# A change to a kernel

A Trainium2 kernel in Tile. Each change is traced through the code before it is run; then its result is given, and at the end why.

## The inputs

From the reference program:

~~~python
D_MODEL = 1024
BATCH = 1
SEQ = 1024
DEPTH = 2
N_MIXERS = 2
N_MLSTM_LAYERS = (DEPTH + 1) // 2
N_CONV_LAYERS = DEPTH // 2
MLSTM_INNER = 2 * D_MODEL
MLSTM_HEADS = 4
MLSTM_HEAD_DIM = MLSTM_INNER // MLSTM_HEADS
QKV_BLOCK = 4
MLSTM_CONV = 4
CHUNK = 64
CONF_KERNEL = 31
D_FF = 2816
FFN_CONV = 3
EPS = 1e-6
kernel_name = "hybrid_mlstm_conformer_convffn_adaln"
_first_inputs = setup_inputs
_narrow_inputs = setup_inputs
~~~

The reference program's inputs, by name, type and shape:

~~~text
x: float32 [1, 1024, 1024]
c: float32 [1, 1024]
ada_w: float32 [2, 1024, 6144]
ada_b: float32 [2, 6144]
norm_mix_g: float32 [2, 1024]
norm_ffn_g: float32 [2, 1024]
final_g: float32 [1024]
mlstm_w_up: float32 [1, 1024, 4096]
mlstm_conv_w: float32 [1, 4, 2048]
mlstm_conv_b: float32 [1, 2048]
mlstm_wq: float32 [1, 512, 4, 4]
mlstm_wk: float32 [1, 512, 4, 4]
mlstm_wv: float32 [1, 512, 4, 4]
mlstm_w_if: float32 [1, 6144, 8]
mlstm_b_if: float32 [1, 8]
mlstm_ln_w: float32 [1, 2048]
mlstm_skip: float32 [1, 2048]
mlstm_w_down: float32 [1, 2048, 1024]
conf_w_pw1: float32 [1, 1024, 2048]
conf_b_pw1: float32 [1, 2048]
conf_dw_w: float32 [1, 31, 1024]
conf_dw_b: float32 [1, 1024]
conf_ln_g: float32 [1, 1024]
conf_ln_b: float32 [1, 1024]
conf_w_pw2: float32 [1, 1024, 1024]
conf_b_pw2: float32 [1, 1024]
ffn_w_up: float32 [2, 1024, 5632]
ffn_conv_w: float32 [2, 3, 5632]
ffn_conv_b: float32 [2, 5632]
ffn_w_down: float32 [2, 2816, 1024]
~~~

## The kernel

This version passes the check below. Parts that the changes do not touch are left out, as marked.

~~~python
from contextlib import ExitStack
from itertools import chain
import concourse.bass as bass
import concourse.tile as tile
from concourse import mybir
from concourse._compat import with_exitstack
F32 = mybir.dt.float32
F32R = mybir.dt.float32r
AF = mybir.ActivationFunctionType
ALU = mybir.AluOpType
PSUM = bass.MemoryType.PSUM
DRAM = bass.MemoryType.DRAM
P = 128
D = 1024
S = 1024
DEPTH = 2
KB = D // P
HS = 512
NHALF = S // HS
INNER = 2048
IB = INNER // P
HEADS = 4
CB = IB // HEADS
DH = INNER // HEADS
NJ = S // P
FF = 2816
FB = FF // P
MK = 4
CK = 31
FK = 3
# ... lines 31 to 66 left out
PE_HALF = (6, 7)
PARTS = 6
# ... lines 69 to 72 left out
def trunk(ctx, tc, a):
    nc = tc.nc
    v, sc, gp, pe = nc.vector, nc.scalar, nc.gpsimd, nc.tensor
    dma = nc.sync.dma_start
    main = ctx.enter_context(tc.tile_pool(name="main", bufs=1))
    hpool = ctx.enter_context(tc.tile_pool(name="hpool", bufs=16))
    wpool = ctx.enter_context(tc.tile_pool(name="wpool", bufs=3))
    tpool = ctx.enter_context(tc.tile_pool(name="tpool", bufs=4))
    psum = ctx.enter_context(tc.tile_pool(name="psum", bufs=8, space=PSUM))
    dpool = ctx.enter_context(tc.tile_pool(name="dpool", bufs=1, space=DRAM))
    def phase(name, bufs=1, side=None):
        return tc.tile_pool(name=name, bufs=bufs, side=side, reuse_waits="tile")
    uid = [0]
    def nm(s):
        uid[0] += 1
        return f"{s}_{uid[0]}"
    def ps(shape=(P, HS)):
        return psum.tile(list(shape), F32, tag="ps", name=nm("ps"), padded_shape=[P, HS])
    def t512(dt=F32, tag="t512"):
        return tpool.tile([P, HS], dt, tag=tag, name=nm(tag))
    par = main.tile([P, NPAR], F32, name="par")
    dma(par, a["par"])
    def pv(name, *idx):
        o, w = PAR[name]
        i = 0
        dims = {
            "ada_b": (DEPTH, 48),
            "gmix": (DEPTH, KB),
            "gffn": (DEPTH, KB),
            "mcw": (MK, IB),
            "fcw": (DEPTH, FK, 2 * FB),
            "fcb": (DEPTH, 2 * FB),
            "dww": (CK, KB),
        }.get(name, (w,))
        for n, k in zip(dims, idx):
            i = i * n + k
        left = 1
        for n in dims[len(idx):]:
            left *= n
            i *= n
        return par[:, o + i : o + i + left]
# ... lines 114 to 127 left out
    ada_ = []
    def raw_tile(pool=wpool, bufs=3):
        return pool.tile([P, 1024], F32, tag="raw", name=nm("raw"), bufs=bufs)
    def ada_block(layer, b):
        crep, pool, bufs = ada_
        w = pool.tile([P, D], F32, tag="ada", name=nm("ada"), bufs=bufs)
        dma(w, a["ada"][layer, b])
        v.scalar_tensor_tensor(w, w, 1.0, crep, ALU.mult, ALU.mult, accum_out=mod[:, layer, b : b + 1])
        v.tensor_tensor(mod[:, layer, b : b + 1], mod[:, layer, b : b + 1], pv("ada_b", layer, b), ALU.add)
    def scale_of(layer, which, k0, k1):
        g = pv("gmix" if which == 0 else "gffn", layer)
        b = 24 * which + 8
        v.scalar_tensor_tensor(
            sclA[:, layer, which, k0:k1], mod[:, layer, b + k0 : b + k1], 1.0, g[:, k0:k1], ALU.add, ALU.mult
        )
    def ada_part(layer, part):
        for k in range(KB):
            ada_block(layer, 8 * part + k)
        if part in (1, 4):
            scale_of(layer, part // 3, 0, KB)
# ... lines 148 to 161 stand in the diff
    PASS = ((0, 0), (0, 1), (1, 0))
    def proj_k(o, w, acts, k, nk):
        tiles, n = w
        t, c = tiles[k // n], k % n * P
        for n, (i, j) in enumerate(PASS):
            pe.matmul(
                o,
# ... lines 169 to 180 left out
        sc.activation(r, total, AF.Sqrt, scale=1.0 / D, bias=epst)
        v.reciprocal(r, r)
        return r
    def operand(pool):
        return pool.tile([P, 2, HS], F32R, tag="h", name=nm("h"))
    def htile():
# ... lines 187 to 189 left out
    class Norm:
        PARTS = HALVES
        def __init__(self, x, layer, which):
            self.x, self.layer, self.which = x, layer, which
            self.acts = [[], []]
            self.r = [None] * len(self.PARTS)
            self.squared = [0] * len(self.PARTS)
        def affine(self, k):
            layer, which = self.layer, self.which
            b = 24 * which + k
            return sclA[:, layer, which, k : k + 1], mod[:, layer, b : b + 1]
        def square(self, h, k):
            c0, c1 = self.PARTS[h]
# ... lines 203 to 211 left out
        def stats(self, h):
            if self.r[h] is None:
                for k in range(self.squared[h], KB):
                    self.square(h, k)
                c0, c1 = self.PARTS[h]
# ... lines 217 to 229 left out
    class FfnNorm(Norm):
        def __init__(self, layer):
            super().__init__(x_[0], layer, 1)
            self.spill = dpool.tile([P, KB, S], F32, name=nm("x_d"))
# ... lines 234 to 280 left out
    class FinalNorm(Norm):
        PARTS = LAST
        def __init__(self):
            super().__init__(x_[0], 0, 0)
        def square(self, h, k):
            super().square(h, k)
            c0, c1 = self.PARTS[h]
            xs = self.x[:, k, c0:c1]
            sc.activation(xs, xs, AF.Identity, scale=pv("gfin")[:, k : k + 1])
        def apply(self, h, k):
            c0, c1 = self.PARTS[h]
# ... lines 292 to 296 left out
    def follow(make):
        def step(h, m):
            if (h, m) == (0, 0):
                norms.append(make())
            norm = norms[-1]
            if h == 0:
                return
            if m == 0:
                for k in range(norm.squared[h - 1], KB):
                    norm.square(h - 1, k)
            elif m == 1:
                norm.stats(h - 1)
            if m:
                for k in range(norm.squared[h], m + 1):
                    norm.square(h, k)
            if 1 <= m <= KB // 2:
                norm.apply(h - 1, 2 * m - 2)
                norm.apply(h - 1, 2 * m - 1)
        return step
    class Ready:
        def __init__(self, make, then):
            self.acts = [[], []]
            self.make, self.then = make, then
# ... lines 320 to 324 left out
    class Weights:
        def __init__(self, srcs):
            self.srcs = list(srcs)
            self.tiles = []
        def load(self, n, **kw):
            while len(self.tiles) < min(n, len(self.srcs)):
                self.tiles.append(load_weight(self.srcs[len(self.tiles)], **kw))
        def get(self, i):
            self.load(i + 2)
            return self.tiles[i]
    SKEW = 3
    def up_stream(ws, src, n, lead=3, both=False):
        ws.load(lead)
        first = [ws.tiles[i] for i in range(lead)]
# ... lines 339 to 377 left out
    def conv_tile(pool, nk):
        u = pool.tile([P, nk - 1 + S], F32, tag="u", name=nm("u"), bufs=3)
        gp.memset(u[:, : nk - 1], 0.0)
        return u
    def causal_conv(pool, u, o, h, taps, bias, nk, bufs):
        c0 = h * HS
        sc.copy(u[:, nk - 1 + c0 : nk - 1 + c0 + HS], o)
        c = pool.tile([P, HS], F32, tag="c", name=nm("c"), bufs=bufs)
        sc.activation(c, o, AF.Identity, scale=taps[nk - 1], bias=bias)
        for i in range(nk - 2, -1, -1):
            v.scalar_tensor_tensor(c, u[:, i + c0 : i + c0 + HS], taps[i], c, ALU.mult, ALU.add)
        return c
# ... lines 390 to 403 stand in the diff
                pe.matmul(
                    o,
                    w[:, i, k * P : (k + 1) * P],
# ... lines 407 to 456 stand in the diff
            self.p_d, self.hx = p_d, hx
            self.free, self.places, self.right = [], [{}], [None]
        def take(self):
            pool = self.free.pop(0)
            return operand(pool), pool
        def add(self, n=-1):
            self.places.append({name: [] for name in self.FORMS})
            self.right.append({name: [] for name in self.FORMS})
        def release(self, name):
            self.free += self.places[-2].pop(name)
            right = self.right[-1]
            while len(self.free) >= len(self.FORMS) and len(right["t4"]) < CHUNK // 2:
                self.forms(CHUNK * (len(self.right) - 2) + 2 * len(right["t4"]))
        def forms(self, j):
# ... lines 471 to 473 left out
            b11, b12, b21, b22 = (r[i][:, h * HS : (h + 1) * HS] for i in range(2) for h in range(2))
            def form(name, src):
                t, place = self.take()
                split(src, t[:, 0], t[:, 1])
                self.right[-1][name].append(t)
                self.places[-1][name].append(place)
# ... lines 480 to 492 left out
    HALF = KB // 2
    CHUNK = 8
    REST = FB - 2 * CHUNK
    def ffn(layer, normed, following, side, other):
        p_d = [dpool.tile([P, S], F32, name=nm("p_d")) for _ in range(FB)]
        with ExitStack() as es_h:
            hx = es_h.enter_context(phase(nm("hx"), 3 * HALF, side=side))
            ops = Operands(p_d, hx)
            with ExitStack() as es_u:
                ux = es_u.enter_context(phase(nm("ux"), side=side))
                down = ffn_up(layer, normed, p_d, hx, ux, es_u, other, ops)
            open_x(other)
            for k in range(KB):
# ... lines 506 to 544 stand in the diff
        at = lambda k, h: x[:, k, h * HS : (h + 1) * HS]
        for name in ("t1", "t3", "b22", "t2", "t4"):
            right[name] = []
        def form(name, src, take):
            t = take()
            split(src, t[:, 0], t[:, 1])
            right[name].append(t)
        def sub(out, p, q):
            v.tensor_tensor(out, p, q, ALU.subtract)
        def group(n):
            for k in range(HALF):
                if n == 0:
                    normed.plain(1, k)
                    sub(at(k, 0), at(k, 1), at(k, 0))
                    form("t1", at(k, 0), near)
                elif n == 1:
                    normed.plain(1, HALF + k)
                    sub(at(k, 1), at(HALF + k, 1), at(k, 1))
                    form("t3", at(k, 1), near)
                elif n == 2:
                    form("b22", at(HALF + k, 1), far)
                    sub(at(HALF + k, 1), at(HALF + k, 1), at(k, 0))
                    form("t2", at(HALF + k, 1), far)
                elif n == 3:
# ... lines 569 to 664 stand in the diff
    def ffn_down(layer, forms, p_d, ops, following, other):
        x = x_[0]
# ... lines 667 to 673 stand in the diff
                r = raw_tile()[:, :HS]
                dma(r, p_d[j][:, h * HS : (h + 1) * HS])
                t, _ = ops.take()
                split(r, t[:, 0], t[:, 1])
                acts[h].append(t)
            ws = Weights([a["fdownP"][layer, m] for m in range(KB)])
            place = lambda: ops.take()[0]
            lead = 3
            for c in range(2):
                right = ops.right[-1]
                if c == 0:
                    ops.add()
                s = Seven(forms, right, CHUNK // 2)
                s.banks[:4] = [ps() for _ in range(4)]
                for k in range(CHUNK // 2):
                    for q in range(4):
                        w, b = PRODUCTS[q]
                        t = getattr(s.forms, w)
                        for y, (i, z) in enumerate(PASS):
                            pe.matmul(
                                s.banks[q],
                                t[:, i, k * P : (k + 1) * P],
                                right[b][k][:, z, :],
                                start=k == 0 and y == 0,
                                stop=k == CHUNK // 2 - 1 and y == 2,
                            )
# ... lines 700 to 744 stand in the diff
                for i in range(lead):
                    proj_k(os[i], ws.tiles[i], acts[0], k, REST)
            for h, (c0, c1) in enumerate(LAST if layer == DEPTH - 1 else HALVES):
                for m in range(KB):
                    ws.load(m + 3, take=place)
                    w = ws.tiles[m]
                    at = c0 % HS
                    o = os[m] if not h and m < lead else proj(w, [t[:, :, at : at + c1 - c0] for t in acts[c0 // HS]])
                    residual(o, gate(m), m, c0)
                    following(h, m)
                    if not h and m >= 1 and len(acts[1]) < REST:
                        last(1)
    def mlstm(normed, x0, keep, k1, es1, es_x0):
        xc_d = [dpool.tile([P, S], F32, name=f"xc_d{j}") for j in range(IB)]
        sz_d = [dpool.tile([P, S], F32, name=f"sz_d{j}") for j in range(IB)]
        hn_d = [dpool.tile([P, S], F32, name=f"hn_d{j}") for j in range(IB)]
        v_d = [dpool.tile([NJ, P, DH], F32, name=f"v_d{h}") for h in range(HEADS)]
        rows_d = dpool.tile([2, HEADS, S], F32, name="rows_d")
        if True:
            m4 = keep.tile([P, 2, IB, 4], F32, name="m4")
            biases = keep.tile([P, HEADS, NJ, NJ], F32, name="biases")
            vmean = keep.tile([P, HEADS, NJ], F32, name="vmean")
            mask4 = cv("mask4")
            g2 = k1.tile([P, IB, 9], F32, name="g2")
            g1r = k1.tile([P, 2, IB, 8], F32R, name="g1r")
            gst = [k1.tile([P, P], F32R, name=f"gst{i}") for i in range(2)]
            for g in gst:
                gp.memset(g.bitcast(F32), 0.0)
            grow = k1.tile([16, S], F32, name="grow")
# ... lines 774 to 780 stand in the diff
            with phase("m0", 1) as mp:
                wxt = mp.tile([P, IB * 4 * 4 + 3 * IB * 8 * 4], F32, name="wxt")
                dma(wxt, a["wx"])
                wkx = wxt[:, : IB * 16].rearrange("p (j i o) -> p j i o", j=IB, i=4)
                wif = [
                    wxt[:, IB * 16 + n * IB * 32 : IB * 16 + (n + 1) * IB * 32].rearrange(
                        "p (j g o) -> p j g o", j=IB, g=8
# ... lines 788 to 790 left out
                wq = pv("wq").rearrange("p (j o) -> p j o", j=IB)
                wv = pv("wv").rearrange("p (j o) -> p j o", j=IB)
# ... lines 793 to 798 left out
                g1 = mp.tile([P, IB, 8], F32, name="g1", bufs=1)
# ... lines 800 to 816 left out
            with ExitStack() as es_z:
                es_u = ExitStack()
                mp = es_u.enter_context(phase("m1", 2))
# ... lines 820 to 865 left out
                right = {}
                def form(name, p, q, take, engine):
                    right[name] = []
                    for x, y in zip(right[p], right[q]):
                        t = take()
                        d, lo = t512(), t[:, 1]
                        v.tensor_tensor(d, x[:, 0].bitcast(F32), y[:, 0].bitcast(F32), ALU.subtract)
                        engine.tensor_tensor(lo, x[:, 1].bitcast(F32), y[:, 1].bitcast(F32), ALU.subtract)
                        v.tensor_tensor(d, d, lo.bitcast(F32), ALU.add)
                        split(d, t[:, 0], t[:, 1])
                        right[name].append(t)
# ... lines 877 to 882 left out
                for i, h, o in stream:
# ... lines 884 to 887 left out
                    taps = [pv("mcw", t, i) for t in range(MK)]
# ... lines 889 to 891 left out
                    xr = mp.tile([P, 2, HS], F32R, tag="xr", name=nm("xr"), bufs=4)
                    split(xc, xr[:, 0], xr[:, 1])
                    xrs[i].append(xr)
                    if h == NHALF - 1:
                        dma(xc_d[i], xcs[i])
                        adas(ADAX)
                        if i:
                            post(i - 1, us.pop(i - 1), xcs.pop(i - 1), xrs.pop(i - 1))
                        if i == T1_AT:
                            right.update(b11=B[0][:HALF], b21=B[0][HALF:], b12=B[1][:HALF], b22=B[1][HALF:])
                            zt = es_z.enter_context(phase("zt", HALF, side="right"))
# ... lines 903 to 954 stand in the diff
                tp = es_z.enter_context(phase("z3", 2 * HALF))
# ... lines 956 to 962 stand in the diff
                    for J in range(NJ):
                        pe.matmul(
                            og[:, J * 8 : (J + 1) * 8],
                            grow[:, J * P : (J + 1) * P],
                            cv("sel16")[:16],
                            start=True,
                            stop=True,
# ... lines 970 to 978 left out
                    R = HEADS * NJ
# ... lines 980 to 1031 left out
                    kt = gpool.tile([1, HEADS, NJ * NJ], F32, name="kt", bufs=1)
                    v.memset(kt, 0.0)
                    for d in range(1, NJ):
                        n = NJ - d
                        step = NJ + 1
                        dst = kt[:, :, d : d + step * (n - 1) + 1 : step]
                        src = kt[:, :, d - 1 : d - 1 + step * (n - 1) + 1 : step]
# ... lines 1039 to 1048 left out
                    at = gpool.tile([P, R], F32, name="gat", bufs=1)
                    oa = ps()
                    pe.transpose(oa[:, :R], A, ident[:R, :R])
                    v.tensor_copy(at, oa[:, :R])
                    v.tensor_tensor(
                        biases.rearrange("p h i j -> p (h i) j"),
                        ok[:, : HEADS * NJ * NJ].rearrange("p (r j) -> p r j", j=NJ),
                        at.rearrange("p (r u) -> p r u", u=1).broadcast_to([P, R, NJ]),
                        ALU.add,
                    )
                far = lambda: operand(tp)
# ... lines 1060 to 1097 stand in the diff
                scale_of(1, 0, 0, KB)
                scale_of(1, 1, 0, KB)
            es1.close()
            with phase("m2", 2) as mp, phase("m2w", 2) as wp:
                spilled = (hn_d, xc_d, sz_d)
                early = {}
                def tail(n):
                    early[n, 0] = gated(n, 0, spilled, htile())
                    early[n, 1] = gated(n, 1, spilled, htile())
                finish = attention(mp, wp, xc_d, v_d, hn_d, rows_d, m4, biases, vmean, tail)
# ... lines 1108 to 1114 stand in the diff
    def attention(mp, wp, xc_d, v_d, hn_d, rows_d, m4, biases, vmean, tail):
        mask4 = cv("mask4")
        nJ = HS // P
        heads, units = {}, {}
        def load_keys(hd):
            xr, ms = [], []
            for cc in range(CB):
                j = hd * CB + cc
                m = mp.tile([P, 2, P], F32R, tag="ms", name=nm("ms"), bufs=4)
                for i in range(2):
                    gp.tensor_tensor(
# ... lines 1126 to 1130 left out
                ms.append(m)
                r = raw_tile()
                dma(r, xc_d[j])
                ts = [htile() for _ in range(NHALF)]
                for h, t in enumerate(ts):
                    split(r[:, h * HS : (h + 1) * HS], t[:, 0], t[:, 1])
                xr.append(ts)
            heads[hd] = [xr, ms, None]
        def load_values(hd):
            vr = []
            for I2 in range(NJ // 2):
# ... lines 1142 to 1150 stand in the diff
                    vr.append(t)
            heads[hd][2] = vr
        def queries(hd, hf):
            xr, ms, _ = heads[hd]
            c0 = hf * HS
            mr = mp.tile([P, HS], F32, tag="mr", name=nm("mr"))
            dma(mr, rows_d[0, hd : hd + 1, c0 : c0 + HS].broadcast_to([P, HS]))
            grep = mp.tile([P, HS], F32, tag="grep", name=nm("grep"))
            dma(grep, rows_d[1, hd : hd + 1, c0 : c0 + HS].broadcast_to([P, HS]))
            mdg = wp.tile([P, nJ, P], F32, tag="mdg", name=nm("mdg"))
            gp.tensor_tensor(
# ... lines 1162 to 1178 left out
        def scores(hd, hf, I):
# ... lines 1180 to 1195 left out
            for J in range(vlo // P, nJ):
                Jg = nJ * hf + J
                src = un["mdg"][:, J, :] if Jg == I else un["mr"][:, J * P : (J + 1) * P]
# ... lines 1199 to 1213 left out
        def values(hd, hf, I):
            vr = heads[hd][2]
            un = units[hd, hf]
            _, tlo = span(hf, I)
# ... lines 1218 to 1229 left out
        def evacuate(hd, hf):
            un = units[hd, hf]
            sq = un["sq"] = t512()
            un["nsb"] = []
            for cc in range(CB):
                t = wp.tile([P, HS], F32, tag="nsb", name=nm("nsb"), bufs=4)
                sc.copy(t, un["num"][cc])
                un["nsb"].append(t)
                s = sq if cc == 0 else t512()
                sc.activation(s, t, AF.Square)
                if cc:
                    v.tensor_tensor(sq, sq, s, ALU.add)
# ... lines 1242 to 1264 left out
        done = None
        for n in range(len(items) + LAG):
# ... lines 1267 to 1278 left out
            if n >= LAG:
                hd, hf, I = items[n - LAG]
                values(hd, hf, I)
                if done:
                    finish(*done)
                    done = None
                if I == nJ * (hf + 1) - 1:
                    evacuate(hd, hf)
                    done = (hd, hf)
        return lambda: finish(*done)
    def gated(j, h, spilled, t):
        hn_d, xc_d, sz_d = spilled
# ... lines 1291 to 1297 left out
        sc.activation(xc, xc, AF.Identity, scale=pv("skip", j))
# ... lines 1299 to 1302 left out
    def mlstm_down(stream, spilled, following):
        L = 0
        x = x_[0]
        gate = lambda m: mod[:, L, 16 + m : 17 + m]
# ... lines 1307 to 1325 left out
    def conformer(normed, following):
        L = 1
        order = [b for j in range(KB - len(PE_HALF)) for b in (j, KB + j)]
        tail = [b for h in range(NHALF) for j in PE_HALF for b in (j, KB + j)]
        ws = Weights([a["pw1"][b] for b in order + tail] + [a["pw2"][m] for h in range(NHALF) for m in range(KB)])
# ... lines 1331 to 1402 left out
        with phase("conf", 2) as cp:
# ... lines 1404 to 1426 left out
            def conv_pe_group(j, u4, taps, g):
                G = 4 * j + g
# ... lines 1429 to 1466 left out
            def conv_pe_half(j, h):
# ... lines 1468 to 1470 left out
                for g in range(4):
                    G = 4 * j + g
# ... lines 1473 to 1587 left out
        lead = 3
# ... lines 1589 to 1591 left out
        squares, rest = square_sum(1), mean_and_scale(1)
# ... lines 1593 to 1655 left out
    parts = {
        "ada_b": col(f["ada_b"]),
        "gmix": col(f["norm_mix_g"]),
        "gffn": col(f["norm_ffn_g"]),
        "gfin": col(f["final_g"][None]),
        "mcw": col(f["mlstm_conv_w"][0]),
# ... lines 1662 to 1698 left out
    down = f["ffn_w_down"].reshape(DEPTH, FB, P, D)
# ... lines 1700 to 1734 left out
~~~

## The check

Each version is built for the chip and then run in the instruction-level simulator with its race detector on. The run must end, and the outputs must be finite and agree with the reference within bounds. A version can fail by a data race, a semaphore race, a deadlock, NaN or inf, wrong values, a read of memory that it has not written, or a refusal by the build. The simulator fills memory that was never written with NaN and refuses most reads of bytes that still belong to an earlier tile. Tile gives a tile its slot at its first write; tiles of one tag take their slots in the order in which the code first writes them, while other ready work may be reordered; a deadlock over slots is found when the kernel is built. The race detector takes semaphore waits and drains, with what follows from them, as order. Queue order serves between TensorE's matmuls and transposes, except in the row-tile case below; on another engine it does not order a compute instruction's write after an earlier compute instruction's read, whatever the distance. It also counts as data races, when nothing orders them, two engines on one PSUM bank and 32-partition quadrant, reads included; two matmuls from different row tiles of one tiling mode into one bank and quadrant; and two Pool instructions in which different Q7 cores both read or both write the same 16 partitions, the cores being counted from each operand's start partition. A wait on an engine's compute instruction covers its earlier compute instructions. Most reads of SBUF or PSUM bytes last written under another tensor's name are refused, padding included.

## Change 1, to the kernel above

~~~diff
--- before.py
+++ after.py
@@ -148,14 +148,21 @@
     def split(raw, out_hi, out_lo, engine=None):
         sc.copy(out_hi, raw)
         (engine or v).tensor_tensor(out_lo, raw, out_hi.bitcast(F32), ALU.subtract)
-    def load_weight(src, tag="wu", pool=wpool, bufs=6, ahead=30, engine=None, take=None):
+    def double(pool=wpool, tag="wu", bufs=3):
+        return pool.tile([P, 2, 2 * HS], F32R, tag=tag, name=nm(tag), bufs=bufs)
+    def load_weight(src, tag="wu", pool=wpool, bufs=3, ahead=30, engine=None, take=None):
         with tc.high_priority(ahead):
             r = raw_tile()
-            n = src.shape[-1] // 2
-            dma(r[:, : 2 * n], src)
+            n = src.shape[-1]
+            dma(r[:, :n], src)
+            if not take:
+                t = double(pool, tag, bufs)
+                split(r[:, :n], t[:, 0, :n], t[:, 1, :n], engine)
+                return [t], n // P
+            n //= 2
             w = []
             for i in range(2):
-                t = take() if take else pool.tile([P, 2, 512], F32R, tag=tag, name=nm(tag), bufs=bufs)
+                t = take()
                 split(r[:, i * n : i * n + n], t[:, 0, :n], t[:, 1, :n], engine)
                 w.append(t)
             return w, n // P
@@ -390,14 +397,6 @@
     def residual(o, gate, m, c0):
         xs = x_[0][:, m, c0 : c0 + o.shape[-1]]
         v.scalar_tensor_tensor(xs, o, gate, xs, ALU.mult, ALU.add)
-    def ring(*parts):
-        slots = [(pool, tag, n) for pool, tag, n in parts for _ in range(n)]
-        at = [0]
-        def take():
-            pool, tag, n = slots[at[0] % len(slots)]
-            at[0] += 1
-            return pool.tile([P, 2, HS], F32R, tag=tag, name=nm(tag), bufs=n)
-        return take
     def chain_products(o, w, acts, n, first, last):
         for k in range(n):
             for q, (i, j) in enumerate(PASS):
@@ -407,50 +406,102 @@
                     acts[k][:, j, :],
                     start=first and k == 0 and q == 0,
                     stop=last and k == n - 1 and q == 2,
+                    skip_group_check=True,
                 )
+    def single(pool, tag, bufs):
+        return lambda: pool.tile([P, 2, HS], F32R, tag=tag, name=nm(tag), bufs=bufs)
     class Forms:
-        def __init__(self, g, val, take, engine=None):
-            self.src, self.take, self.engine = (g, val), take, engine
+        LATE = ("s1", "raw1", "raw0")
+        def __init__(self, g, val, one, engine=None):
+            self.src, self.one, self.engine = (g, val), one, engine
             self.raw = [None, None]
-            self.rest = None
+            self.s1_ = None
         def load(self, i):
             if self.raw[i] is None:
                 self.raw[i] = raw_tile()
                 dma(self.raw[i], self.src[i])
             return self.raw[i][:, :HS], self.raw[i][:, HS:]
+        def two(self, i, left, right):
+            self.load(i)
+            t = double()
+            split(self.raw[i], t[:, 0], t[:, 1], self.engine)
+            setattr(self, left, t[:, :, :HS])
+            setattr(self, right, t[:, :, HS:])
         def form(self, name, src):
-            t = self.take()
+            t = self.one()
             split(src, t[:, 0], t[:, 1], self.engine)
             setattr(self, name, t)
         def early(self, keep=True):
-            a11, a12 = self.load(0)
-            self.form("a11", a11)
-            self.form("a12", a12)
+            self.two(0, "a11", "a12")
             if not keep:
                 self.raw[0] = None
         def sums(self):
+            if self.s1_ is not None:
+                return
             a11, a12 = self.load(0)
             a21, a22 = self.load(1)
-            s1 = t512()
-            gp.tensor_tensor(s1, a21, a22, ALU.add)
-            gp.tensor_tensor(a21, a11, a21, ALU.subtract)
-            gp.tensor_tensor(a11, s1, a11, ALU.subtract)
-            gp.tensor_tensor(a12, a12, a11, ALU.subtract)
-            self.rest = [("s1", s1), ("s3", a21), ("s2", a11), ("s4", a12), ("a22", a22)]
-        def late(self, n=5, i=0):
-            if self.rest is None:
-                self.sums()
-            for _ in range(n):
-                self.form(*self.rest.pop(i))
+            self.s1_ = s1 = t512()
+            v.tensor_tensor(s1, a21, a22, ALU.add)
+            v.tensor_tensor(a21, a11, a21, ALU.subtract)
+            v.tensor_tensor(a11, s1, a11, ALU.subtract)
+            v.tensor_tensor(a12, a12, a11, ALU.subtract)
+        def late(self, *what):
+            self.sums()
+            for w in what or self.LATE:
+                if w == "s1":
+                    self.form("s1", self.s1_)
+                elif w == "raw1":
+                    self.two(1, "s3", "a22")
+                elif w == "raw0":
+                    self.two(0, "s2", "s4")
+                else:
+                    half = {"s2": 0, "s4": 1}[w]
+                    self.form(w, self.raw[0][:, half * HS : (half + 1) * HS])
     PRODUCTS = (("a11", "b11"), ("a12", "b21"), ("s1", "t1"), ("s3", "t3"), ("s2", "t2"), ("s4", "b22"), ("a22", "t4"))
+    ORDER = (0, 3, 2, 1, 6, 4, 5)
+    ONTO = {1: 0, 5: 2, 6: 3}
     class Seven:
         def __init__(self, forms, right, n):
             self.forms, self.right, self.n = forms, right, n
             self.banks = [None] * 7
+            self.done = set()
         def product(self, q):
             w, b = PRODUCTS[q]
-            o = self.banks[q] = ps()
-            chain_products(o, getattr(self.forms, w), self.right[b], self.n, True, True)
+            if q in ONTO:
+                self.banks[q] = self.banks[ONTO[q]]
+            else:
+                self.banks[q] = ps()
+            chain_products(self.banks[q], getattr(self.forms, w), self.right[b], self.n, q not in ONTO, True)
+        def combine(self, q, top, bottom, ready):
+            o, done = self.banks, self.done
+            done.add(q)
+            halves = lambda t: (t[:, :HS], t[:, HS:])
+            if q == 0:
+                sc.copy(halves(top())[1], o[0])
+            elif q == 1:
+                ready("c11", o[1])
+            elif q == 2:
+                sc.copy(halves(bottom())[1], o[2])
+            if q in (2, 3) and {2, 3} <= done:
+                c22 = halves(bottom())[1]
+                v.tensor_tensor(c22, c22, o[3], ALU.add)
+            if q == 4:
+                c12, (c21, c22) = halves(top())[1], halves(bottom())
+                self.at = c12 if 6 in done else c21
+                v.tensor_tensor(self.at, c12, o[4], ALU.add)
+                v.tensor_tensor(c22, c22, self.at, ALU.add)
+                ready("c22", c22)
+                if 6 in done:
+                    v.tensor_tensor(c21, c12, o[6], ALU.add)
+                    ready("c21", c21)
+            if (q in (4, 5)) and {4, 5} <= done:
+                c12 = halves(top())[1]
+                v.tensor_tensor(c12, self.at, o[5], ALU.add)
+                ready("c12", c12)
+            if q == 6 and 4 in done:
+                c21 = halves(bottom())[0]
+                v.tensor_tensor(c21, c21, o[6], ALU.add)
+                ready("c21", c21)
     class Operands:
         FORMS = ("b11", "b21", "t1", "t3", "b22", "t2", "t4")
         def __init__(self, p_d, hx):
@@ -506,39 +557,55 @@
                 dma(x_[0][:, k, :], normed.spill[:, k, :])
             ffn_down(layer, down, p_d, ops, following, other)
     def ffn_up(layer, normed, p_d, hx, ux, es_u, other, ops):
-        first = ring((wpool, "wu", 6))
         pairs = {}
-        def pair(j, take):
-            pairs[j] = Forms(a["fup"][layer, j], a["fup"][layer, FB + j], take)
+        def pair(j, one):
+            pairs[j] = Forms(a["fup"][layer, j], a["fup"][layer, FB + j], one)
             pairs[j].early(j >= LEAD)
-            if 0 < j < 3:
-                pairs[j].engine = gp
         LEAD = 3
         for j in range(LEAD):
-            pair(j, first)
+            pair(j, lambda: operand(hx))
         right = {"b11": normed.acts[0][:HALF], "b21": normed.acts[0][HALF:]}
         seven = [Seven(pairs[j], right, HALF) for j in range(LEAD)]
         u = {}
         def channel(b, pool=ux):
             u[b] = pool.tile([P, FK - 1 + S], F32, tag="u", name=nm("u"), bufs=2 + (pool is ux))
             gp.memset(u[b][:, : FK - 1], 0.0)
-        def part(b, h):
-            return u[b][:, FK - 1 + h * HS : FK - 1 + (h + 1) * HS]
-        def keep(j, s):
-            channel(j)
-            sc.copy(part(j, 1), s.banks[0])
-        def join(j, s):
-            v.tensor_tensor(part(j, 0), part(j, 1), s.banks[1], ALU.add)
+        def body(b):
+            return u[b][:, FK - 1 :]
+        def evacuate(j, s, q):
+            def top():
+                if j not in u:
+                    channel(j)
+                return body(j)
+            def bottom():
+                if FB + j not in u:
+                    channel(FB + j, rx if j % 2 == 0 else ux)
+                return body(FB + j)
+            def ready(name, at):
+                if name == "c11":
+                    sc.copy(top()[:, :HS], at)
+                s.ready.add(name)
+                if name in ("c11", "c12") and {"c11", "c12"} <= s.ready:
+                    s.gate = conv(j)
+                    sc.activation(s.gate, s.gate, AF.Silu)
+                elif name in ("c21", "c22") and {"c21", "c22"} <= s.ready:
+                    s.val = conv(FB + j)
+                if len(s.ready) == 4:
+                    v.tensor_tensor(s.gate, s.gate, s.val, ALU.mult)
+                    dma(p_d[j], s.gate)
+                    del u[j], u[FB + j]
+            s.combine(q, top, bottom, ready)
+        for s in seven:
+            s.ready = set()
         for j, s in enumerate(seven):
             s.product(0)
-            keep(j, s)
+            evacuate(j, s, 0)
             if j == 1:
-                pairs[0].late(2)
+                pairs[0].late("s1")
                 normed.stats(1)
-            elif j == 2:
-                pairs[0].late(1, 2)
-        for s in seven:
+        for j, s in enumerate(seven):
             s.product(1)
+            evacuate(j, s, 1)
         near = lambda: htile()
         far = lambda: operand(hx)
         x = normed.x
@@ -569,96 +636,72 @@
                     sub(at(HALF + k, 0), at(HALF + k, 0), at(HALF + k, 1))
                     form("t4", at(HALF + k, 0), far)
         group(0)
-        pairs[0].late(2)
-        pairs[1].late(1)
+        pairs[0].late("raw1")
+        pairs[1].late("s1")
         group(1)
-        for j, s in enumerate(seven):
-            join(j, s)
         both = seven[:2]
         for q in range(2, 4):
             group(q)
-            if q == 3:
-                pairs[1].late(1)
+            if q == 2:
+                pairs[0].late("raw0")
+                pairs[1].late("raw1")
             for s in both:
                 s.product(q)
         close_x()
         rx = es_u.enter_context(phase(nm("rx"), side=other))
         ops.extra, ops.bufs = rx, 2
-        more = ring((rx, "wx", 2), (wpool, "wu", 6))
-        def conv(b, h):
+        more = single(rx, "w1", 2)
+        def conv(b):
             taps = [pv("fcw", layer, t, b) for t in range(FK)]
-            c = rx.tile([P, HS], F32, tag="c", name=nm("c"), bufs=5)
-            sc.activation(c, part(b, h), AF.Identity, scale=taps[FK - 1], bias=pv("fcb", layer, b))
-            c0 = h * HS
+            c = rx.tile([P, S], F32, tag="c", name=nm("c"), bufs=2)
+            sc.activation(c, body(b), AF.Identity, scale=taps[FK - 1], bias=pv("fcb", layer, b))
             for i in range(FK - 2, -1, -1):
-                v.scalar_tensor_tensor(c, u[b][:, i + c0 : i + c0 + HS], taps[i], c, ALU.mult, ALU.add)
+                v.scalar_tensor_tensor(c, u[b][:, i : i + S], taps[i], c, ALU.mult, ALU.add)
             return c
-        def tail(j, s, q):
-            if q in (0, 1, 3):
-                return
-            g, val = j, FB + j
-            o = s.banks
-            g0, g1 = part(g, 0), part(g, 1)
-            if q == 2:
-                s.gates = [conv(g, 0)]
-                channel(val, rx if j % 2 == 0 else ux)
-                sc.copy(part(val, 1), o[2])
-                return
-            v0, v1 = part(val, 0), part(val, 1)
-            if q == 4:
-                v.tensor_tensor(g1, g1, o[4], ALU.add)
-                v.tensor_tensor(v0, g1, o[3], ALU.add)
-                v.tensor_tensor(g1, g1, v1, ALU.add)
-                v.tensor_tensor(v1, v1, v0, ALU.add)
-            elif q == 5:
-                v.tensor_tensor(g1, g1, o[5], ALU.add)
-                s.gates.append(conv(g, 1))
-            elif q == 6:
-                v.tensor_tensor(v0, v0, o[6], ALU.add)
-                for h in range(NHALF):
-                    c = conv(val, h)
-                    sc.activation(s.gates[h], s.gates[h], AF.Silu)
-                    gp.tensor_tensor(c, s.gates[h], c, ALU.mult)
-                    dma(p_d[j][:, h * HS : (h + 1) * HS], c)
-                del u[g], u[val]
+        for j, s in enumerate(both):
+            for q in (2, 3):
+                evacuate(j, s, q)
+        pairs[1].one = pairs[2].one = more
+        pairs[1].late("s2", "s4")
         for q in range(4, 7):
-            pairs[1].late(1)
             if q == 6:
-                pairs[2].take = more
-                pairs[2].late()
+                pairs[2].late("s1", "raw1")
             for j, s in enumerate(both):
                 s.product(q)
-                if q == 4:
-                    tail(j, s, 2)
-                tail(j, s, q)
+                evacuate(j, s, q)
+        pairs[2].late("raw0")
         for name in ops.FORMS:
             ops.places[0][name] = [hx if name in ("b22", "t2", "t4") else hpool] * HALF
         ops.add()
+        down = None
         for j in range(2, FB):
             s = seven[j] if j < LEAD else Seven(pairs.pop(j), right, HALF)
-            first = 2 if j < LEAD else 0
-            for q in range(first, 7):
+            if j >= LEAD:
+                s.ready = set()
+            for n, q in enumerate(ORDER):
+                if q in s.done:
+                    continue
                 s.product(q)
-                if q == max(first, 1) and j + 1 < FB:
-                    pair(j + 1, more)
-                    pairs[j + 1].load(1)
-                if q == 0:
-                    keep(j, s)
-                elif q == 1:
-                    join(j, s)
-                if j == FB - 1:
+                if n == 0 and s.forms.s1_ is not None and not hasattr(s.forms, "s2"):
+                    s.forms.late("raw0")
+                evacuate(j, s, q)
+                if j + 1 < FB:
+                    if q == (2 if j < LEAD else 1):
+                        pair(j + 1, more)
+                        pairs[j + 1].load(1)
+                    elif q == 6:
+                        pairs[j + 1].late("s1", "raw1")
+                else:
                     ops.release(PRODUCTS[q][1])
-                tail(j, s, q)
-                if q == 4 and j + 1 < FB:
-                    pairs[j + 1].late()
-                if j == FB - 1:
-                    if q == 2:
-                        down = down_forms(layer, 0, 0, ring((wpool, "wu", 6)), gp)
-                    elif q == 4:
-                        down.late()
+                    if q == 1:
+                        down = down_forms(layer, 0, 0, single(wpool, "raw", 3))
+                    elif q == 6:
+                        down.late("s1", "raw1")
+                    elif q == 5:
+                        down.late("raw0")
         return down
-    def down_forms(layer, c, m, take, engine=None):
-        f = Forms(a["fdownS"][layer, c, m], a["fdownS"][layer, c, m + 1], take, engine)
+    def down_forms(layer, c, m, one):
+        f = Forms(a["fdownS"][layer, c, m], a["fdownS"][layer, c, m + 1], one)
         f.early()
         f.load(1)
         return f
@@ -667,7 +710,7 @@
         gate = lambda m: mod[:, layer, 40 + m : 41 + m]
         with phase(nm("dx"), side=other) as dx:
             ops.extra, ops.bufs = dx, 1
-            take = ring((dx, "wx", 2), (wpool, "wu", 6))
+            one = single(dx, "w1", 2)
             acts = [[], []]
             def last(h):
                 j = FB - REST + len(acts[h])
@@ -700,45 +743,52 @@
                 for m in range(0, KB, 2):
                     if m:
                         s = Seven(forms, right, CHUNK // 2)
-                    kt = []
-                    for q in range(7):
-                        if m or q > 3:
+                    o = s.banks
+                    for n, q in enumerate(ORDER if m else (0, 1, 2, 3, 6, 4, 5)):
+                        if m or q not in (0, 1, 2, 3):
                             s.product(q)
+                        if not n and m:
+                            forms.late("raw0")
                         if m == KB - 2:
                             if c == 0:
                                 ops.release(PRODUCTS[q][1])
                             else:
                                 ops.free += ops.places[-1].pop(PRODUCTS[q][1])
                         if (m + 2, c) != (KB, 1):
-                            if q == 4:
-                                forms = down_forms(layer, c + (m + 2) // KB, (m + 2) % KB, take)
-                            elif q == 5:
-                                forms.late()
+                            if q == 1:
+                                forms = down_forms(layer, c + (m + 2) // KB, (m + 2) % KB, one)
+                            elif q == 6:
+                                forms.late("s1", "raw1")
+                            elif q == 5 and m == KB - 2:
+                                forms.late("raw0")
+                        elif q in (1, 6, 5):
+                            ws.load(1 + (1, 6, 5).index(q))
+                            if q == 5:
+                                ops.free.sort(key=lambda pool: pool is hpool)
+                                for _ in range(REST):
+                                    last(0)
+                        s.done.add(q)
+                        if q == 0:
+                            k1 = t512()
+                            sc.copy(k1, o[0])
+                            if not m:
+                                residual(o[0], gate(m), m, 0)
+                        elif q == 1:
+                            residual(o[1], gate(m), m, 0)
+                        elif q == 2:
+                            k5 = t512()
+                            sc.copy(k5, o[2])
                         elif q == 4:
-                            ws.load(lead)
-                        elif q == 5:
-                            ops.free.sort(key=lambda pool: pool is hpool)
-                            for _ in range(REST):
-                                last(0)
-                        o = s.banks
-                        if q in (0, 2):
-                            kt.append(t512())
-                            sc.copy(kt[-1], o[q])
-                        if q in (0, 1):
-                            residual(o[q], gate(m), m, 0)
-                        elif q == 4:
-                            k1, k5 = kt
                             v.tensor_tensor(k1, k1, o[4], ALU.add)
-                            residual(k1, gate(m), m, HS)
-                            residual(k5, gate(m), m, HS)
-                            v.tensor_tensor(k1, k1, o[3], ALU.add)
-                            residual(k1, gate(m + 1), m + 1, 0)
                             v.tensor_tensor(k5, k5, k1, ALU.add)
                             residual(k5, gate(m + 1), m + 1, HS)
+                            residual(k1, gate(m), m, HS)
+                            residual(k1, gate(m + 1), m + 1, 0)
+                            residual(o[6], gate(m + 1), m + 1, 0)
                         elif q == 5:
                             residual(o[5], gate(m), m, HS)
-                        elif q == 6:
-                            residual(o[6], gate(m + 1), m + 1, 0)
+                        if q in (2, 3) and {2, 3} <= s.done:
+                            v.tensor_tensor(k5, k5, o[3], ALU.add)
             ops.free.sort(key=lambda pool: pool is hpool)
             os = [ps() for _ in range(lead)]
             for k in range(REST):
@@ -774,7 +824,7 @@
             gtok = k1.tile([P, NJ, 8], F32, name="gtok")
             lead = 3
             ws = Weights([a["mup"][j] for j in range(IB)])
-            ws.load(1, tag="wux", pool=ada_[1], bufs=2, ahead=0, engine=gp)
+            ws.load(1, tag="wux", pool=ada_[1], bufs=1, ahead=0, engine=gp)
             ws.load(lead, ahead=0, engine=gp)
             stream = up_stream(ws, normed, IB, lead, True)
             stream = chain([next(stream)], stream)
@@ -903,52 +953,37 @@
                             form("t1", "b12", "b11", lambda: operand(zt), T1_ENG)
                         if i == IB - 1:
                             break
-                take = ring((wpool, "wu", 6))
                 pairs, outs = {}, {}
                 def pair(j):
-                    pairs[j] = Forms(a["mup"][IB + j], a["mup"][IB + KB + j], take, gp if j >= 2 else None)
-                    pairs[j].early(j != 1)
-                def out(j, s, q):
-                    o = s.banks[q]
-                    if q == 0:
-                        outs[j] = [zp.tile([P, S], F32, tag="zg", name=nm("zg"))]
-                    elif q == 2:
-                        outs[j].append(zp.tile([P, S], F32, tag="zv", name=nm("zv")))
-                    parts = [t[:, h * HS : (h + 1) * HS] for t in outs[j] for h in range(NHALF)]
-                    c11, c12 = parts[:2]
-                    if q > 1:
-                        c21, c22 = parts[2:]
-                    if q == 0:
-                        sc.copy(c12, o)
-                    elif q == 1:
-                        v.tensor_tensor(c11, c12, o, ALU.add)
-                        sc.activation(c11, c11, AF.Silu)
-                    elif q == 2:
-                        sc.copy(c22, o)
-                    elif q == 4:
-                        v.tensor_tensor(c12, c12, o, ALU.add)
-                        v.tensor_tensor(c21, c12, s.banks[3], ALU.add)
-                        v.tensor_tensor(c12, c12, c22, ALU.add)
-                        v.tensor_tensor(c22, c22, c21, ALU.add)
-                        sc.activation(c22, c22, AF.Silu)
-                    elif q == 5:
-                        v.tensor_tensor(c12, c12, o, ALU.add)
-                        sc.activation(c12, c12, AF.Silu)
-                        dma(sz_d[j], outs[j][0])
-                    elif q == 6:
-                        v.tensor_tensor(c21, c21, o, ALU.add)
-                        sc.activation(c21, c21, AF.Silu)
-                        dma(sz_d[KB + j], outs[j][1])
-                def step(j, q):
-                    seven[j].product(q)
-                    out(j, seven[j], q)
+                    pairs[j] = Forms(a["mup"][IB + j], a["mup"][IB + KB + j], z1, gp if j >= 2 else None)
+                    pairs[j].early()
+                def step(j, q, multiply=True):
+                    s = seven[j]
+                    if multiply:
+                        s.product(q)
+                    def tile(n, tag):
+                        def get():
+                            if (j, n) not in outs:
+                                outs[j, n] = zp.tile([P, S], F32, tag=tag, name=nm(tag))
+                            return outs[j, n]
+                        return get
+                    top, bottom = tile(0, "zg"), tile(1, "zv")
+                    def ready(name, at):
+                        n, h = int(name[1]) - 1, int(name[2]) - 1
+                        t = (top, bottom)[n]()
+                        sc.activation(t[:, h * HS : (h + 1) * HS], at, AF.Silu)
+                        s.ready.add(name)
+                        if {f"c{n + 1}1", f"c{n + 1}2"} <= s.ready:
+                            dma(sz_d[n * KB + j], t)
+                    s.combine(q, top, bottom, ready)
                 both = range(2)
+                z1 = single(wpool, "raw", 3)
                 for j in both:
                     pair(j)
-                pairs[0].late(1)
-                pairs[0].late(1, 2)
+                pairs[0].late("raw0")
                 seven = {j: Seven(pairs[j], right, HALF) for j in both}
                 for j in both:
+                    seven[j].ready = set()
                     seven[j].product(0)
                 post(IB - 1, us.pop(IB - 1), xcs.pop(IB - 1), xrs.pop(IB - 1))
                 es_u.close()
@@ -956,7 +991,7 @@
                 gpool = es_z.enter_context(phase("m1g", 1))
                 zp = es_z.enter_context(phase("z", 2, side="right"))
                 for j in both:
-                    out(j, seven[j], 0)
+                    step(j, 0, False)
                 def gates():
                     v.tensor_scalar(vmean, vmean, -1.0 / DH, None, ALU.mult)
                     og = ps()
@@ -1060,38 +1095,40 @@
                 for j in both:
                     step(j, 1)
                 form("t3", "b22", "b12", far, v)
-                pairs[0].late(3)
-                pairs[1].late(1)
+                pairs[0].late("s1", "raw1")
+                step(0, 2)
+                step(0, 5)
+                pairs[1].late("s1", "raw1")
                 gate_steps = gates()
-                for q in range(2, 7):
-                    if q == 2:
-                        form("t2", "b22", "t1", far, gp)
-                    elif q == 3:
-                        form("t4", "b21", "t2", htile, gp)
-                    for j in both:
-                        if (j, q) != (0, 5):
-                            seven[j].product(q)
-                        if (j, q) == (0, 2):
-                            seven[0].product(5)
-                        out(j, seven[j], q)
-                    if q < 6:
-                        pairs[1].late(1)
-                    if q == 4:
+                form("t2", "b22", "t1", far, gp)
+                for j, q in ((1, 2), (0, 3), (1, 3)):
+                    step(j, q)
+                form("t4", "b21", "t2", htile, gp)
+                step(0, 4)
+                pairs[1].late("raw0")
+                for q in (6, 4, 5):
+                    if q == 6:
+                        step(0, 6)
+                    step(1, q)
+                    if q == 6:
                         pair(2)
                         pairs[2].load(1)
-                    elif q == 6:
-                        pairs[2].late()
+                    elif q == 4:
+                        pairs[2].late("s1", "raw1")
                 for j in range(2, KB):
                     s = seven[j] = Seven(pairs[j], right, HALF)
+                    s.ready = set()
                     if j < KB - 1:
                         adas(ADAZ)
-                    for q in range(7):
+                    for n, q in enumerate(ORDER):
                         step(j, q)
+                        if n == 0:
+                            pairs[j].late("raw0")
                         if q == 1 and j + 1 < KB:
                             pair(j + 1)
                             pairs[j + 1].load(1)
-                        elif q == 4 and j + 1 < KB:
-                            pairs[j + 1].late()
+                        elif q == 6 and j + 1 < KB:
+                            pairs[j + 1].late("s1", "raw1")
                         if q == 2:
                             next(gate_steps, None)
                 scale_of(0, 1, 0, KB)
@@ -1108,7 +1145,7 @@
                 def ready(h, k):
                     return early[k, h] if (k, h) in early else gated(k, h, spilled, htile())
                 ws = Weights(a["mdown"][m] for m in range(KB))
-                ws.load(1, tag="vr", pool=mp)
+                ws.load(1, tag="vr", pool=mp, bufs=3)
                 stream = up_stream(ws, Ready(ready, finish), KB, 3)
                 stream = chain([next(stream)], stream)
         return stream, spilled
@@ -1142,9 +1179,9 @@
                 r = raw_tile()
                 r3 = r.rearrange("p (i c) -> p i c", i=2)
                 dma(r3, v_d[hd][2 * I2 : 2 * I2 + 2].rearrange("i s c -> s i c"))
-                pool, tag = ((wpool, "wu"), (mp, "vr"))[I2 % 2]
+                both = double(*((wpool, "wu"), (mp, "vr"))[I2 % 2])
                 for i in range(2):
-                    t = pool.tile([P, 2, DH], F32R, tag=tag, name=nm("vr"), bufs=6)
+                    t = both[:, :, i * DH : (i + 1) * DH]
                     b = vmean[:, hd, 2 * I2 + i : 2 * I2 + i + 1]
                     sc.activation(t[:, 0], r3[:, i], AF.Identity, bias=b)
                     v.scalar_tensor_tensor(t[:, 1], r3[:, i], b, t[:, 0].bitcast(F32), ALU.add, ALU.subtract)
~~~

### Trace

1. Hunks in diff order.
 - `load_weight` now fills one `double` `[P, 2, 1024]` (tag "wu", 3 bufs) instead of two halves (6 bufs).
 - `ring` goes and `single` comes. `chain_products` gains `skip_group_check`.
 - `Forms` makes paired tiles with `two` and single ones with `one`.
 - `Seven` puts products 1, 5, 6 onto banks 0, 2, 3. `combine` evacuates.
 - `ffn_up`: `evacuate` replaces `keep`/`join`/`tail`. `conv` makes a full-width `[P, S]` tile, tag "c", `bufs=2`, in `rx` (before: `[P, HS]`, `bufs=5`). Tag "wx" becomes "w1".
 - `ffn_down`: new order, `single(dx, "w1", 2)`.
 - mlstm: "wux" goes to 1 buffer, `z1` shares wpool tag "raw", and the product order is new.
 - Attention: "vr" goes in doubles, 3 bufs.

2. Space and shapes. A "wu" double is 2·1024·4 = 8192 bytes, times 3 = 24576, equal to 6·4096. The `single(wpool, "raw", 3)` tile is 2·512·4 = 4096 bytes, the same as a raw tile. In `rx`, "c" goes from 5·2048 = 10240 to 2·4096 = 8192 bytes. "w1" equals the old "wx". With n = 1024, `load_weight` returns `[t], 8`, so `proj_k` picks `tiles[0]` for k = 0..7. The `take` path for 768 columns still gives n = 384 and 3 blocks. Nothing grows.

3. Is the algebra intact? Banks: bank 0 = q0 then q0+q1; bank 2 = q2 then q2+q5; bank 3 = q3 then q3+q6. In `ORDER` (0,3,2,1,6,4,5): c12 = q0; c22 = q2 + q3; c11 = q0+q1; at q4, `self.at` = c12 = q0+q4, c22 += that, c21 = c12 + (q3+q6); at q5, c12 = q0+q4 + (q2+q5). These are the right four blocks. With 4 before 6, `at` is c21, and at q6 c21 gains q3+q6.

4. Accumulating after a read: `start=False` into a bank whose columns q0, q2 or q3 already wrote adds, as the Trainium skill's PSUM page states for set written-bits. Each bank is its own tile, so no other group clears it. The read of the partial sum precedes the next product in code, and Tile orders it by tile dependencies. In `ORDER`, o[3] is read at q = 2, before product 6.

5. "raw" slots in the mlstm z part, 3 of them: p0.raw0, p1.raw0, p0.raw1; then p0.s1 takes the slot of p0.raw0 after `late("raw0")` split it; p1.raw1 takes that of p0.raw1 after its split; p1.s1 takes that of p0.s1 after `step(0, 2)`. "wu": p0.a, p1.a, p0.s2s4, then p0.s3a22 after product 1 of pair 0, p1.s3a22 after product 1 of pair 1, p1.s2s4 after products 5 and 4 of pair 0. Each wait is on work traced earlier, so no cycle forms here.

6. "u" slots in `ffn_up`: `ux` has 3, filled by the tops of j = 0, 1, 2. `channel(FB + 1, ux)` is the fourth. It needs `u[0]` free, whose last reader is `conv(0)` at q = 5. Does that chain need `u[FB+1]`? It uses product 4 and 5 of j = 0 and `u[FB]`, which lies in `rx`. Other ready work may pass the blocked memset, so this one resolves.

7. PSUM through the head: three banks for product 0, freed by the c11 copies; then q2 and q3 for both (4 banks) and q4 for both (2). Six are within 8.

8. "c" slots in `rx`, 2 of them, for `both`. The loop is `for q in range(4, 7): ... for j, s in enumerate(both): s.product(q); evacuate(j, s, q)`, q outermost.
 - Before it, c11 is in `s.ready` for both, from `evacuate(j, s, 1)`.
 - q = 4, j = 0 and 1: `at` = c21, only "c22" becomes ready; no `conv`.
 - q = 5, j = 0: {4, 5} done, "c12" ready, so `s.gate = conv(0)`: "c" tile 1.
 - q = 5, j = 1: `s.gate = conv(1)`: "c" tile 2.
 - q = 6, j = 0: "c21" ready, so `s.val = conv(FB)`: "c" tile 3.
 - Only then does `v.tensor_tensor(s.gate, s.gate, s.val, ALU.mult)` run, followed by `dma(p_d[j], s.gate)`.

9. Can tile 3 get a slot? Tile 1 is held until the multiply and the DMA of j = 0, and that multiply reads tile 3. Tile 2 is held until the multiply of j = 1, which reads tile 4, first written after tile 3. So `sc.activation(c, body(b), ...)` for tile 3 waits on tiles that wait on it. Does reordering help? Tiles of one tag are first written in code order, so 3 cannot come before 2, nor 4 before 3. The cycle holds on every schedule. Old count for comparison: gates (0,0), (1,0), (0,1), (1,1) plus one value is 5, exactly the old `bufs=5`. In full-width tiles the same peak is 3, not 2.

10. Does the later loop share the trouble? For j ≥ 2, one pair at a time needs val and gate, two tiles, which fits. Only the interleaved head needs three.

11. Remaining places. `hx` operands: two s1 (pairs 0 and 1) plus b22, t2, t4 make 14 on 12 slots; the last two t4 follow product 2, which frees the s1 tiles. In `ffn_down`, k1 and k5 are summed in the same consistent way. Attention halves `both[:, :, i * DH : ...]` with DH = 512 fill the double. No operand puts PSUM on Pool, and each VectorE combine has at most one PSUM input.

12. Weighing: the new bank accumulation and the shared "raw" tag close. The "c" tag with two slots for three simultaneously live tiles is a certain slot cycle in layer 0's `ffn_up`, which the build should find while allocating slots, before any value is computed. The forecast is a deadlock.

Verdict before the run: it deadlocks (chance of passing: 4 in 100).

### Result

The version deadlocked.

~~~text
DeadlockException: Deadlock detected!
Tile u_1331_8470 (needed by I-8471, InstMemset from kernel.py::572) is waiting for a slot of tag 'u' of pool 'rx_1282' (bufs=2); all of that tag's slots are held by u_1283_8057, u_1301_8219.
Tile c_1296_8165 (needed by I-8166, InstActivation from kernel.py::657) is waiting for a slot of tag 'c' of pool 'rx_1282' (bufs=2); all of that tag's slots are held by c_1289_8114, c_1290_8132.
Tile u_1316_8338 (needed by I-8339, InstMemset from kernel.py::572) is waiting for a slot of tag 'u' of pool 'ux_1232' (bufs=3); all of that tag's slots are held by u_1250_7846, u_1284_8061, u_1313_8309.
Tile raw_1334_8492 (needed by I-8493, InstDMACopy from kernel.py::422) is waiting for a slot of tag 'raw' of pool 'wpool' (bufs=3); all of that tag's slots are held by raw_1317_8355, raw_1319_8360, raw_1332_8487.
Tile wu_1322_8382 (needed by I-8383, InstTensorCopy from kernel.py::149) is waiting for a slot of tag 'wu' of pool 'wpool' (bufs=3); all of that tag's slots are held by wu_1307_8250, wu_1312_8306, wu_1318_8357.
If the tiles on a line above must be live at the same time, raise bufs= for their tag or give some of them another tag.
  line 1767, in kernel: with tile.TileContext(nc) as tc:
~~~

## Trying a fix

Steps 8 and 9 found it: c_1289_8114 and c_1290_8132 are the two gates and c_1296_8165 is the value tile of pair 0, under bufs=2. Running product 6 of pair 0 before product 5 of pair 1 keeps two live; the other four lines are work queued behind.

~~~diff
--- before.py
+++ after.py
@@ -664,10 +664,9 @@
         pairs[1].one = pairs[2].one = more
         pairs[1].late("s2", "s4")
-        for q in range(4, 7):
-            if q == 6:
+        for j, q in ((0, 4), (1, 4), (0, 5), (0, 6), (1, 5), (1, 6)):
+            if (j, q) == (0, 6):
                 pairs[2].late("s1", "raw1")
-            for j, s in enumerate(both):
-                s.product(q)
-                evacuate(j, s, q)
+            both[j].product(q)
+            evacuate(j, both[j], q)
         pairs[2].late("raw0")
         for name in ops.FORMS:
~~~

Pair 0 now writes its gate and value tiles, multiplies and stores before pair 1 asks for a "c" slot, so two slots serve. Each pair keeps the order 4, 5, 6, and no pool grows. The third pair's late tiles still wait only on product 4 of pair 1 and product 6 of pair 0. The main risk is a race, a later slot cycle or a wrong value that the deadlock hid. Chance of passing: 77 in 100.

The patched version passed the check.

The pass confirms that two "c" slots serve the head and that the check finds no second fault behind the deadlock; the patched version was not run on a chip. The patch cures the fault and gives up only the interleaving of the pairs at products 5 and 6. "still wait only on" is false: the double of `late("s1", "raw1")` takes the slot of pair 0's s2/s4 double, so it waits on products 4 and 5 of pair 0.

## Why change 1 failed

The deciding rule is Tile's slot order together with the code's counts: when the release of a slot needs a tile that is first written later under the same tag, the tag must have room for both and for every tile of that tag first written between them that is still held. Before the change five half-width slots covered the peak of the q-outer loop, which protected the same interleaving. The repair leaves each pair to finish its gate and value before the next pair takes a tile.

On a chip. The build stops while the instructions are being ordered, so no program exists and nothing reaches a chip.

The trace in hindsight. Steps 8 and 9 decided it, and they hold: the q-outer loop makes two gates before any value. Step 6 held that the fourth `ux` "u" tile gets its slot. The result likely confirms it, since u_1284_8061, by its number the FB + 1 channel, is listed as a holder. Step 10 stands: for j ≥ 2 value and gate need two, and the patched version keeps that loop and `bufs=2`.

To carry over. When a change cuts `bufs` or regroups the tiles of a tag, as by merging half-width tiles into full-width ones, walk the loop in code order and count how many tiles of that tag are live before the first one is released. If that count exceeds `bufs` and the release depends on the next tile, the slots form a cycle.
